# A change to a kernel

A Trainium2 kernel in raw Bass. Each change is traced through the code before it is run; then its result is given, and at the end why.

## The inputs

From the reference program:

~~~python
D_MODEL = 2048
BATCH = 1
SEQ = 256
DEPTH = 1
DEC_BATCH = 8
DEC_SEQ = 4
PAST_LEN = 2048
PAGE_SIZE = 128
N_BRANCH = 3
BRANCH_W = 3 * D_MODEL // 8
DK_A = 128
DV_A = 128
H_A = BRANCH_W // DV_A
CONV_W = 4
CHUNK_A = 64
DK_B = 64
DV_B = 128
H_B = BRANCH_W // DV_B
GLA_RANK = 16
GLA_NORMALIZER = 16.0
CHUNK_B = 16
N_C = 64
H_C = BRANCH_W // N_C
DECAY_LORA = 64
AAA_LORA = 64
GATE_LORA = 128
GN_EPS = 64e-5
D_FF = 5504
NORM_EPS = 1e-6
QKV_A = 2 * H_A * DK_A + H_A * DV_A
A_COLS = (QKV_A, H_A * DV_A, H_A, H_A)
B_COLS = (H_B * DK_B, H_B * DK_B, H_B * DV_B, H_B * DV_B, GLA_RANK)
C_COLS = (BRANCH_W, BRANCH_W, BRANCH_W, DECAY_LORA, AAA_LORA, GATE_LORA)
N_A = sum(A_COLS)
N_B = sum(B_COLS)
N_CC = sum(C_COLS)
N_GATE = N_BRANCH * D_MODEL
IN_COLS = (N_A, N_B, N_CC, N_GATE)
N_IN = sum(IN_COLS)
kernel_name = 'hybrid_gdn_gla_rwkv7_macaron_step'
~~~

The reference program's inputs, by name, type and shape:

~~~text
x_prompt: float32 [1, 256, 2048]
x_sample: float32 [8, 4, 2048]
state_gdn: float32 [1, 8, 6, 128, 128]
state_gdn_conv: float32 [1, 8, 3, 2304]
state_gla: float32 [1, 8, 6, 64, 128]
state_rwkv: float32 [1, 8, 12, 64, 64]
state_rwkv_shift: float32 [1, 8, 1, 2560]
w_in: float32 [1, 2048, 14108]
conv_a: float32 [1, 4, 2304]
a_log: float32 [1, 6]
dt_bias: float32 [1, 6]
gdn_norm: float32 [1, 128]
gla_gk_up: float32 [1, 16, 384]
gla_gk_bias: float32 [1, 384]
gla_norm: float32 [1, 128]
rwkv_mu: float32 [1, 2560]
rwkv_w0: float32 [1, 768]
rwkv_w_up: float32 [1, 64, 768]
rwkv_a0: float32 [1, 768]
rwkv_a_up: float32 [1, 64, 768]
rwkv_g_up: float32 [1, 128, 768]
rwkv_k_k: float32 [1, 768]
rwkv_k_a: float32 [1, 768]
rwkv_r_k: float32 [1, 768]
rwkv_ln_w: float32 [1, 768]
rwkv_ln_b: float32 [1, 768]
w_branch: float32 [1, 3, 768, 2048]
w_out: float32 [1, 2048, 2048]
norm_ff1: float32 [1, 2048]
w_ff1_up: float32 [1, 2048, 11008]
w_ff1_down: float32 [1, 5504, 2048]
norm_mix: float32 [1, 2048]
norm_ff2: float32 [1, 2048]
w_ff2_up: float32 [1, 2048, 11008]
w_ff2_down: float32 [1, 5504, 2048]
norm_final: float32 [2048]
~~~

## The kernel

This version passes the check below. Parts that the changes do not touch are left out, as marked.

~~~python
import math
from contextlib import ExitStack
import concourse.bass as bass
from concourse import mybir
F32 = mybir.dt.float32
F32R = mybir.dt.float32r
ALU = mybir.AluOpType
ACT = mybir.ActivationFunctionType
ADD, SUB, MUL = ALU.add, ALU.subtract, ALU.mult
P = 128
D = 2048
KD = D // P
TP, NSEQ, TS = 256, 8, 4
# ... lines 14 to 18 left out
BT = BW // P
# ... lines 20 to 26 left out
BLOCKS = ((0, 128, CP), (128, 128, CP), (256, 32, CS))
# ... lines 28 to 57 left out
    use, group = [0] * RING, 2
# ... lines 59 to 62 left out
        use = [u + p["times"] * c for u, c in zip(use, p["per"])]
# ... lines 64 to 73 left out
def build(nc, i, o):
    ctx = ExitStack()
    with ctx:
# ... lines 77 to 109 left out
        seqmask = fixed("seqmask", [32, NSEQ])
# ... lines 111 to 122 left out
        ybuf = ymap("ybuf", [P, 3 * BT, NT])
        YB, YA, YC = 0, BT, 2 * BT
# ... lines 125 to 142 left out
        ps = ctx.enter_context(nc.psum_tensor("ps", [P, 8, 512], F32))
# ... lines 144 to 304 left out
            def weave(units):
                for j, k in woven_units("pe", units):
                    name, it, s = WOVEN_SLOTS[j]
                    p, q, r = PLAN[name], s % RING, s % 4
                    if k == 0 and r == 0:
                        pe.wait_ge(acc_empty, p["group0"] + it * p["groups"] + s // 4)
                    if k == 0:
                        pe.wait_ge(lo_ready[q], use(p, s, it) + 2)
                    for c in range(2):
                        mm = three(ps[:, 6 + c, 0:NT], q, (2 * k + c) * P, xh[:, 4 * r + k, :],
                                   xl[:, 4 * r + k, :], r == 0 and k == 0, r == 3 and k == 3)
                    if k == 3:
                        mm.then_inc(multiplied[q], 1)
# ... lines 318 to 368 left out
        def act_program(act):
            def split(place):
# ... lines 371 to 373 left out
                act.activation(hi[:, q, :], raw[:, q, :], ACT.Copy).then_inc(hi_ready[q], 1)
            def phase(name):
                p = PLAN[name]
                size = {"up": 4, "do": p["n"], "br": 2}.get(name[0:2], 4)
                def body(it):
                    for s in range(p["n"]):
# ... lines 380 to 386 left out
                        if name.startswith("up"):
# ... lines 388 to 395 left out
                            act.activation(hidh[:, bass.ds(m, 1), :], prodt[:, 1:2, :],
                                           ACT.Copy).then_inc(hid_hi, 1)
# ... lines 398 to 401 left out
                        if name == "branch" and g % 3 == 2:
                            act.wait_ge(sem("gated"), it * 4 + 2 * (g // 3 + 1))
                            pair = bass.ds((it * 2 + g // 3) * 2, 2)
                            act.activation(xh[:, pair, :], merged[:, pair, :], ACT.Copy).then_inc(sem("merged_hi"), 1)
                turns(act, p, body, name == LAST)
            def weave(units):
                for j, k in woven_units("act", units):
                    name, it, s = WOVEN_SLOTS[j]
                    p, q = PLAN[name], s % RING
                    if k == 0:
                        split(ahead(p, s, it))
                    if k < 3 or s % 4 < 3:
                        continue
                    g = it * p["groups"] + s // 4
                    G = p["group0"] + g
                    n = G - PLAN["inA"]["group0"]
                    act.wait_ge(multiplied[q], use(p, s, it) + 2)
                    if n:
                        act.wait_ge(sem("kept_stored"), 16 * n)
                    else:
                        act.wait_ge(sem("consts"), 2)
                    if name == "inA":
                        act.activation(kept[:, :, GAP:SEQW], ps[:, 6:8, 0:TP], ACT.Copy)
                        act.activation(kept[:, :, SEQW:PW].rearrange("p c (b t) -> p c b t", t=GAP + TS)[:, :, :, GAP:],
                                       ps[:, 6:8, TP:NT].rearrange("p c (b t) -> p c b t", t=TS),
                                       ACT.Copy).then_inc(acc_empty, 1)
                        dst, src = projA[:, 2 * g:2 * g + 2, :], kept[:, :, :]
                    else:
                        act.activation(kept[:, :, 0:NT], ps[:, 6:8, 0:NT], ACT.Copy).then_inc(acc_empty, 1)
                        m = n - GROUPS_A
                        dst = (projB[:, 2 * m:2 * m + 2, :] if name != "gate" else
                               gatesD[:, g // 8, g % 8 * 2 * NT:(g % 8 * 2 + 2) * NT].rearrange("p (c t) -> p c t", c=2))
                        src = kept[:, :, 0:NT]
                    act.wait_ge(acc_empty, G + 1)
                    act.dma_start(dst, src).then_inc(sem("kept_stored"), 16)
# ... lines 437 to 453 left out
        def act_split(act, src, dst, n, done):
            for k in range(n):
                act.activation(dst[:, k, :], src[:, k, :], ACT.Copy).then_inc(done, 1)
        def act_setup(act):
            pass
        def act_norm(act, n):
# ... lines 460 to 464 left out
            def high(k):
                act.wait_ge(sem("normed_ready"), n * KD + k + 1)
                act.activation(xh[:, k, :], normed[:, k % 2, :], ACT.Copy).then_inc(sem("xn_hi"), 1)
# ... lines 468 to 574 left out
            def weave(units):
                for j, k in woven_units("dve", units):
                    name, it, s = WOVEN_SLOTS[j]
                    if k == 3:
                        split(ahead(PLAN[name], s, it))
# ... lines 580 to 654 left out
            def link(self, ins):
                self.n += 1
                ins.then_inc(sem(self.name), 1)
                self.eng.wait_ge(sem(self.name), self.n)
            def mark(self, ins, step):
                self.done[step] = self.done.get(step, 0) + 1
                ins.then_inc(sem(step), 1)
                if self.name != "pe_chain":
                    self.eng.wait_ge(sem(step), self.done[step])
            def need(self, step, by=1):
                self.needed[step] = self.needed.get(step, 0) + by
                self.eng.wait_ge(sem(step), self.needed[step])
# ... lines 667 to 673 left out
        proj = Map(arena0, y_c)("proj", [P, 24, PW])
        NEG = -math.exp(-0.5)
        def kind(b):
            t0, n, c = BLOCKS[b]
# ... lines 678 to 690 left out
        def maps_C(n, tag):
# ... lines 692 to 701 left out
            for k in ("kl", "bl", "rr", "aa"):
                t[k] = m(k + tag, [P, 3, n])
            for k in ("klT", "blT", "aT", "vT"):
# ... lines 705 to 707 left out
            for k in ("w", "zb", "nv", "z"):
                t[k] = (f if n == P else m)(k + tag, [P, 3, P])
            t["pl"] = m("pl" + tag, [P, 3, 8])
# ... lines 711 to 714 left out
            else:
                t["sd"] = m("sdC", [P, NSEQ, P])
                t["s0"] = m("s0C", [P, NSEQ, P])
# ... lines 718 to 723 stand in the diff
        wloraC = preC("wloraC", [P, BW])
        gupC = Map(y_c - BW * 4 - 64, y_c)("gupC", [P, BW])
# ... lines 726 to 737 left out
        def region(r, n, m, rows=None):
            rows = slice(0, n) if rows is None else rows
            return psf[rows, r * 1024:(r + 1) * 1024].rearrange("p (h t) -> p h t", t=P)[:, 0:6, 0:m]
# ... lines 741 to 744 left out
        def bc(ap, axis, size):
            ap = ap.unsqueeze(axis)
            shape = list(ap.shape)
            shape[axis] = size
            return ap.to_broadcast(shape)
# ... lines 750 to 837 left out
        U = dict(feat=6, hist=16, shift=60, rec=6, bfeat=4, lora=6, kk=8, prod=8, tok=2,
                 wz=2, z=1, scz=0, sco=2, s0t=1, ssz=1, sso=3, s8t=1, fin=4,
                 conv=4, head=8, gc=4, aprod=6, az=4, ascz=2, asco=3, assz=0, asso=2,
                 bgk=12, fin2=15, hn=12, afin=8, bfin=10, bprod=3, bsco=1, bsso=4)
# ... lines 842 to 883 left out
        def pe_mixC(pe, weave):
# ... lines 885 to 912 left out
            for b in range(3):
                m, n, c, nch, t0, _ = kind(b)
                t = tC[b // 2]
                for g in range(2):
                    p0 = 3 * g
# ... lines 918 to 954 left out
                    if n == P:
                        for j in range(nch):
# ... lines 957 to 962 left out
                            for p in range(3):
# ... lines 964 to 969 left out
                                pe.matmul(ps[:, 4, p * P:(p + 1) * P], t["blT"][u, p, :], t["z"][u, p, :], start=True, stop=False)
                                mm = pe.matmul(ps[:, 4, p * P:(p + 1) * P], t["klT"][u, p, :], t["vT"][u, p, :], start=False, stop=True)
# ... lines 972 to 980 left out
                    else:
                        for p in range(3):
                            e.eng.wait_ge(sem("C_sd"), 32 * (p0 + p + 1))
                            for k in range(NSEQ):
                                mm = pe.transpose(ps[:, k // 4, k % 4 * P:k % 4 * P + P], t["sd"][:, k, :], ident[:, :])
                            e.mark(mm, "C_s0t")
# ... lines 987 to 996 stand in the diff
                            e.need("ss_z_kept")
                            for par in range(2):
                                q, h = 3 * par + p, slice(64 * par, 64 * par + 64)
                                pe.matmul(ps[h, 5, 0:32], t["z"][0:32, p, h], t["qb"][0:32, q, :], start=True, stop=False, skip_group_check=True)
                                pe.matmul(ps[h, 5, 0:32], t["vT"][0:32, p, h], t["qk"][0:32, q, :], start=False, stop=True, skip_group_check=True)
# ... lines 1002 to 1009 stand in the diff
                            for k in range(NSEQ):
                                mm = pe.transpose(ps[:, k // 4, k % 4 * P:k % 4 * P + P], t["s0"][:, k, :], ident[:, :])
                            e.mark(mm, "C_s8t")
                            weave(U["s8t"])
# ... lines 1014 to 1016 left out
            for p in range(BT):
                mm = pe.matmul(ps[:, p, 0:NT], ones64[:, :], ybuf[:, YC + p, :], start=True, stop=True)
# ... lines 1019 to 1032 left out
            for p in range(BT):
                mm = pe.matmul(ps[:, p, 0:NT], gupC[:, p * P:(p + 1) * P], proj[:, 19, 0:NT], start=True, stop=True)
            e.mark(mm, "hn_sum")
# ... lines 1036 to 1041 stand in the diff
            rep = lambda k: v[:, :, :, k:k + 1].to_broadcast([P, tiles, nch, c])
            return v[:, :, :, 1:], v[:, :, :, 0:c], rep(c // 2), rep(c), v[:, :, :, c]
        def act_mixC(act, weave):
            e = on(act, "act_chain")
            e.need("last_turned")
            e.mark(act.activation(srowC[0:9, :], psf[0:9, 512:512 + N_C], ACT.Copy), "shift_rows")
            for k in range(20):
                m = (18, 19)[k] if k < 2 else k - 2
                e.need("shifted")
                e.link(act.activation(proj[:, m, 0:TP], shB[:, k % 2, 0:TP], ACT.Copy))
                e.mark(act.activation(proj[:, m, TP:NT].rearrange("p (b t) -> p b t", t=TS),
                                      shB[:, k % 2, TP:TP + NSEQ * 7].rearrange("p (b t) -> p b t", t=7)[:, :, GAP:],
                                      ACT.Copy), "compact")
# ... lines 1055 to 1069 left out
            for b in range(3):
                m, n, c, nch, t0, _ = kind(b)
                t = tC[b // 2]
                for g in range(2):
# ... lines 1074 to 1079 left out
                    act.activation(chunks(t["rr"][:, :, :], c), inc, ACT.Exp)
                    act.activation(chunks(t["aa"][:, :, :], c), exc, ACT.Exp)
                    e.mark(act.activation(t["pl"][:, :, 0:nch], last, ACT.Exp), "C_exps")
                    weave(U["feat"] + U["prod"])
                    e.need("C_tok")
                    for k, dst in enumerate(("klT", "blT", "aT", "vT")):
                        cp = act.activation(t[dst][0:n, :, :], ps[0:n, 2 + k, 0:3 * P].rearrange("p (h t) -> p h t", t=P), ACT.Copy)
                    e.mark(cp, "C_tok_kept")
                    weave(U["tok"] + sum(SOLVE[n]) + U["wz"] + U["z"])
                    if n == P:
                        for j in range(nch):
                            weave(U["scz"])
                            e.need("sc_os")
                            e.mark(act.activation(ybuf[:, YC + 3 * g:YC + 3 * g + 3, t0 + CP * j:t0 + CP * j + CP],
                                                  ps[:, 2, 0:3 * CP].rearrange("p (h t) -> p h t", t=CP), ACT.Copy), "sc_o_kept")
# ... lines 1095 to 1104 stand in the diff
        def act_norm_tail(e, act, tag, sq_):
            e.need("fin_eps")
            e.link(act.activation(sq_[:, :, :], sq_[:, :, :], ACT.Ln))
            e.mark(act.activation(sq_[:, :, :], sq_[:, :, :], ACT.Exp, scale=-0.5), "fin_rs")
        def dve_mixC(dve, weave):
# ... lines 1110 to 1155 left out
            for b in range(3):
                m, n, c, nch, t0, _ = kind(b)
# ... lines 1158 to 1161 left out
                for g in range(2):
                    p0 = 3 * g
                    inc, exc, mid, end, _ = cums(csC, p0, b)
                    C = lambda k: chunks(t[k][:, :, :], c)
                    A = lambda k: t[k][:, :, :]
                    e.link(dve.tensor_tensor(C("dm"), inc, mid, SUB))
                    e.link(dve.tensor_tensor(C("ai"), exc, mid, SUB))
                    e.mark(dve.tensor_tensor(C("kl"), end, inc, SUB), "diff")
                    e.need("C_exps")
                    r_, k_ = proj[:, p0:p0 + 3, t0:t0 + n], proj[:, 6 + p0:9 + p0, t0:t0 + n]
                    kk_, bb_ = kkC[:, p0:p0 + 3, t0:t0 + n], bbC[:, p0:p0 + 3, t0:t0 + n]
                    e.link(dve.tensor_tensor(A("ri"), r_, A("ri"), MUL))
                    e.link(dve.tensor_tensor(A("bi"), bb_, A("ki"), MUL))
                    e.link(dve.tensor_tensor(A("ki"), k_, A("ki"), MUL))
                    e.mark(dve.scalar_tensor_tensor(A("ai"), kk_, -1.0, A("ai"), MUL, MUL), "feat")
# ... lines 1177 to 1183 stand in the diff
                    for par in range(2):
                        q = slice(3 * par, 3 * par + 3)
                        mb = lambda k: bc(m[k][:, :], 1, 3)
# ... lines 1187 to 1191 left out
                        if par:
                            e.mark(ins, "mats")
# ... lines 1194 to 1197 left out
                    for par in range(2):
                        e.link(dve.tensor_tensor(t["qk"][0:n, 3 * par:3 * par + 3, :], parity(0, par, n, n), mb("ui"), MUL))
# ... lines 1200 to 1206 stand in the diff
                    e.mark(dve.tensor_copy(t["zb"][0:n, :, :], ps[0:n, 4, 0:3 * P].rearrange("p (h t) -> p h t", t=P)), "C_z_kept")
                    weave(U["z"])
                    if n == P:
                        for j in range(nch):
                            u = slice(CP * j, CP * j + CP)
                            e.need("sc_z")
                            e.mark(dve.tensor_tensor(t["z"][u, :, :], ps[u, 0, 0:3 * P].rearrange("p (h t) -> p h t", t=P),
                                                     t["zb"][u, :, :], ADD), "sc_z_kept")
                            for par in range(2):
                                h = slice(64 * par, 64 * par + 64)
                                e.link(dve.tensor_tensor(t["sw"][h, :, h], t["s"][h, g, :, h],
                                                         t["pl"][h, :, j:j + 1].to_broadcast([64, 3, 64]), MUL))
                            weave(U["scz"])
                            e.need("sc_os")
                            for par in range(2):
                                h = slice(64 * par, 64 * par + 64)
# ... lines 1223 to 1229 left out
                        if b == 1:
# ... lines 1231 to 1233 left out
                            for par in range(2):
                                h = slice(64 * par, 64 * par + 64)
# ... lines 1236 to 1241 left out
                    else:
                        for p in range(3):
                            e.need("C_s0t")
# ... lines 1245 to 1263 stand in the diff
                            if p0 + p:
                                dve.wait_ge(sem("C_so8_stored"), p0 + p)
                            for par in range(2):
                                h = slice(64 * par, 64 * par + 64)
# ... lines 1268 to 1272 left out
                            weave(U["s8t"])
# ... lines 1274 to 1276 left out
            Y = ybuf[:, YC:YC + 6, :]
# ... lines 1278 to 1307 left out
        sqA = preA("sqA", [P, BT, NT])
        def maps_A(n, tag):
# ... lines 1310 to 1316 stand in the diff
            t["eg"] = (al if n == P else m)("eg" + tag, [P, 6, n])
            for k in ("kb", "kd", "vb"):
# ... lines 1319 to 1323 left out
            t["pl"] = m("pl" + tag, [P, 6, 8])
# ... lines 1325 to 1327 left out
            else:
                for k in range(2):
# ... lines 1330 to 1335 stand in the diff
        sqG = finA("sqG", [P, BT, NT])
        zgG = finA("zgG", [P, BT, NT])
# ... lines 1338 to 1360 left out
        def sample_states(pool, e, stored, t, count, tag, src, dst):
            def load(h):
                pool.dma_start(t["s0", h % 2][:, :, :], src(h)).then_inc(sem(f"{tag}_s0_{h % 2}"), 16)
            load(0)
            load(1)
            for h in range(count):
                e.need("s_new")
                pool.dma_start(dst(h), t["s0", h % 2][:, :, :]).then_inc(sem("out_stored"), 16)
# ... lines 1369 to 1374 left out
        def pe_mixA(pe, weave):
# ... lines 1376 to 1395 left out
            for b in range(3):
                m, n, c, nch, t0, _ = kind(b)
# ... lines 1398 to 1408 left out
                for h in range(6):
                    q_, k_ = proj[:, h, cols], proj[:, 6 + h, cols]
# ... lines 1411 to 1425 left out
                if n == P:
                    for j in range(nch):
                        u = slice(CP * j, CP * j + CP)
# ... lines 1429 to 1433 left out
                        for h in range(6):
                            oc = slice(h * CP, (h + 1) * CP)
                            pe.matmul(ps[:, 4, oc], t["s"][:, h, :], proj[:, h, t0 + CP * j:t0 + CP * j + CP], start=True, stop=False)
# ... lines 1437 to 1442 left out
                else:
                    for h in range(6):
# ... lines 1445 to 1453 stand in the diff
                        e.mark(pe.transpose(ps[0:32, 4, 0:P], t["zT"][:, :], ident[:, :]), "ss_zt")
                        e.need("ss_z_kept")
                        pe.matmul(ps[:, 5, 0:32], t["z"][0:32, h, :], t["dt"][0:32, h, :], start=True, stop=True)
                        for k in range(2):
                            mm = pe.matmul(ps[:, k, :].rearrange("p (b v) -> p b v", v=P), t["kd"][0:32, h, :],
                                           t["um"][:, 4 * k:4 * k + 4, :], start=True, stop=True)
# ... lines 1460 to 1463 left out
            pe_head_norm(e, pe, "A", sqG)
# ... lines 1465 to 1470 left out
        def act_mixA(act, weave):
# ... lines 1472 to 1490 left out
            for b in range(3):
                m, n, c, nch, t0, _ = kind(b)
# ... lines 1493 to 1497 left out
                act.activation(t["eg"][:, :, :], region(1, n, n, slice(0, P)), ACT.Exp)
                act.activation(t["pl"][:, :, 0:nch], region(1, n, n, slice(0, P)).rearrange("p h (j t) -> p h j t", t=c)[:, :, :, c - 1], ACT.Exp)
# ... lines 1500 to 1504 left out
                if n == P:
                    for j in range(nch):
                        weave(U["ascz"])
                        e.need("sc_os")
                        e.mark(act.activation(ybuf[:, YA:YA + 6, t0 + CP * j:t0 + CP * j + CP],
                                              ps[:, 4, 0:6 * CP].rearrange("p (h t) -> p h t", t=CP), ACT.Copy), "sc_o_kept")
# ... lines 1511 to 1518 stand in the diff
            e.link(act.activation(zgG[:, :, 0:TP], proj[:, 18:24, GAP:SEQW], ACT.Silu))
            for h in range(6):
                e.link(act.activation(zgG[:, h, TP:NT].rearrange("p (b t) -> p b t", t=TS),
                                      proj[:, 18 + h, SEQW:PW].rearrange("p (b t) -> p b t", t=7)[:, :, GAP:], ACT.Silu))
            act_norm_tail(e, act, "A", sqG)
            weave(U["afin"])
        def dve_mixA(dve, weave):
# ... lines 1526 to 1568 left out
            for b in range(3):
                m, n, c, nch, t0, _ = kind(b)
# ... lines 1571 to 1591 left out
                e.link(dve.tensor_tensor(T("dd"), region(1, n, n), bc(R("gc"), 2, n), SUB))
# ... lines 1593 to 1596 left out
                e.link(dve.tensor_tensor(T("dt"), T("dt"), bc(m["ui"][:, :], 1, 6), MUL))
                e.link(dve.tensor_tensor(T("dd"), T("dd"), bc(R("nb"), 2, n), MUL))
                e.link(dve.tensor_tensor(T("m16"), T("dd"), bc(m["l16"][:, :], 1, 6), MUL))
                if n == P:
                    e.link(dve.tensor_tensor(T("off"), T("dd"), bc(m["off"][:, :], 1, 6), MUL))
                e.link(dve.tensor_tensor(R("nb"), R("nb"), R("gc"), MUL))
                e.need("A_prod")
                e.link(dve.tensor_tensor(T("m16"), region(0, n, n), T("m16"), MUL))
                if n == P:
                    e.link(dve.tensor_tensor(T("off"), region(0, n, n), T("off"), MUL))
                e.link(dve.tensor_tensor(T("dt"), region(1, n, n), T("dt"), MUL))
# ... lines 1608 to 1620 stand in the diff
                    for j in range(nch):
                        u = slice(CP * j, CP * j + CP)
                        e.need("sc_z")
                        e.mark(dve.tensor_tensor(t["z"][u, :, :], region(0, n, P, u), t["zb"][u, :, :], ADD), "sc_z_kept")
                        s, sw = t["s"][:, :, :], t["sw"][:, :, :]
                        e.link(dve.tensor_tensor(sw, s, t["pl"][:, :, j:j + 1].to_broadcast([P, 6, P]), MUL))
                        weave(U["ascz"])
                        e.need("sc_os")
                        e.mark(dve.tensor_tensor(s, region(1, P, P), sw, ADD), "sc_s_kept")
                        weave(U["asco"])
# ... lines 1631 to 1646 stand in the diff
            dve.wait_ge(sem("s_stored"), 1)
            dve.nop().then_inc(sem("A_fin"), 1)
            dve_head_norm(e, dve, "A", sqG, zgG[:, :, :], YA, R_GDN)
            weave(U["afin"])
            dve.nop().then_inc(sem("mixer_done"), 1)
        def dve_head_norm(e, dve, tag, sq_, gate, y0, gain, meanwhile=None):
            Y = ybuf[:, y0:y0 + 6, :]
# ... lines 1654 to 1670 left out
        def maps_B(n, tag):
            m = Map(startB, y_at)
            t = {"qk": m("qk" + tag, [P, 6, n])}
            for k in ("dm", "ri", "ki", "kl", "rr"):
                t[k] = m(k + tag, [P, 3, n])
            t["klT"] = m("klT" + tag, [P, 3, P])
            t["vT"] = m("vT" + tag, [P, 6, P])
            t["pl"] = m("pl" + tag, [P, 3, 8])
            if n == P:
                t["s"] = m("sB", [P, 3, P])
                t["sw"] = m("swB", [P, 3, P])
            else:
# ... lines 1683 to 1688 stand in the diff
        def pool_B(pool, e, stored):
            pool.wait_ge(sem("mixer_done"), 2)
# ... lines 1691 to 1703 left out
        def pe_mixB(pe, weave):
# ... lines 1705 to 1712 left out
            for b in range(3):
                m, n, c, nch, t0, _ = kind(b)
# ... lines 1715 to 1729 left out
                if n == P:
                    for j in range(nch):
                        u = slice(CP * j, CP * j + CP)
                        for par in range(2):
                            h = slice(64 * par, 64 * par + 64)
                            for p in range(3):
                                q, oc = 3 * par + p, slice(p * CP, (p + 1) * CP)
                                pe.matmul(ps[:, par, oc], t["s"][h, p, :], t["rr"][h, p, u], start=True, stop=False)
                                pe.matmul(ps[:, par, oc], t["vT"][u, 2 * p + par, :], t["qk"][u, q, u], start=False, stop=True)
                                mm = pe.matmul(ps[h, 3, p * P:(p + 1) * P], t["klT"][u, p, h], t["vT"][u, 2 * p + par, :], start=True, stop=True)
# ... lines 1740 to 1742 left out
                        e.need("sc_o_kept")
                else:
# ... lines 1745 to 1755 stand in the diff
                            h = slice(64 * par, 64 * par + 64)
                            for k in range(2):
                                mm = pe.matmul(ps[h, 4 + k, :].rearrange("p (b v) -> p b v", v=P), t["klT"][0:32, p, h],
                                               t["vm"][:, par, 4 * k:4 * k + 4, :], start=True, stop=True)
                        e.mark(mm, "B_ss_os")
# ... lines 1761 to 1765 left out
        def act_mixB(act, weave):
# ... lines 1767 to 1771 left out
            for b in range(3):
                m, n, c, nch, t0, _ = kind(b)
# ... lines 1774 to 1779 left out
                act.activation(chunks(t["rr"][:, :, :], c), inc, ACT.Exp)
                e.mark(act.activation(t["pl"][:, :, 0:nch], last, ACT.Exp), "B_exps")
                weave(U["bfeat"])
                e.need("B_prod")
                act.activation(t["klT"][0:n, :, :], ps[0:n, 2, 0:3 * P].rearrange("p (h t) -> p h t", t=P), ACT.Copy)
                e.mark(act.activation(t["vT"][0:n, :, :], region(2, n, P), ACT.Copy), "B_tok_kept")
                weave(U["bprod"])
                if n == P:
                    for j in range(nch):
                        e.need("sc_os")
                        for par in range(2):
                            ins = act.activation(ybuf[:, YB + par:YB + 6:2, t0 + CP * j:t0 + CP * j + CP],
                                                 ps[:, par, 0:3 * CP].rearrange("p (h t) -> p h t", t=CP), ACT.Copy)
                        e.mark(ins, "sc_o_kept")
# ... lines 1794 to 1803 stand in the diff
            e.link(act.activation(proj[:, 12:18, 0:NT], proj[:, 12:18, 0:NT], ACT.Silu))
            split_y(act, Y_ORDER[0:2 * BT])
# ... lines 1806 to 1810 left out
        def split_y(act, tiles):
            for k in tiles:
                act.activation(yh[:, k, :], ybuf[:, k, :], ACT.Copy).then_inc(sem("y_hi"), 1)
        def dve_mixB(dve, weave):
# ... lines 1815 to 1824 left out
            for p in range(3):
                for c, lo_, hi_, s0, s1 in ((CP, 0, lead, 0, TP), (CS, lead, CW, TP, NT)):
                    e.link(dve.tensor_scalar(padB[:, lo_:hi_].rearrange("p (j t) -> p j t", t=c + 1)[:, :, 1:],
                                             gxB[:, p, s0:s1].rearrange("p (j t) -> p j t", t=c), 1.0 / 16, None, MUL))
                e.link(dve.tensor_tensor_scan(csB[:, p, :], notlead[:, :], padB[:, :], 0.0, MUL, ADD))
            e.link(dve.memset(tB[0]["s"][:, :, :], 0.0))
            for b in range(3):
                m, n, c, nch, t0, _ = kind(b)
# ... lines 1833 to 1839 left out
                C = lambda k: chunks(t[k][:, :, :], c)
                A = lambda k: t[k][:, :, :]
                e.link(dve.tensor_tensor(C("dm"), inc, mid, SUB))
                e.mark(dve.tensor_tensor(C("kl"), end, inc, SUB), "diff")
# ... lines 1844 to 1850 stand in the diff
                e.need("B_prod")
                for par in range(2):
                    ins = dve.tensor_tensor(t["qk"][0:n, 3 * par:3 * par + 3, :], parity(0, par, n, n), bc(m["ui"][:, :], 1, 3), MUL)
                    if par:
                        e.mark(ins, "mats")
# ... lines 1856 to 1859 left out
                if n == P:
                    for j in range(nch):
                        s, sw = t["s"][:, :, :], t["sw"][:, :, :]
                        e.link(dve.tensor_tensor(sw, s, t["pl"][:, :, j:j + 1].to_broadcast([P, 3, P]), MUL))
# ... lines 1864 to 1866 left out
                else:
                    for p in range(3):
                        for par in range(2):
                            ins = dve.tensor_tensor(t["vm"][:, par, :, :], bc(t["vT"][0:32, 2 * p + par, :], 1, NSEQ), bc(seqmask[:, :], 2, P), MUL)
                            if par:
                                e.mark(ins, "B_vm")
# ... lines 1873 to 1883 stand in the diff
                            if par:
                                e.mark(ins, "ss_s_kept")
# ... lines 1886 to 1890 left out
            def rest(k0, k1):
                for k in range(k0, k1):
                    y = Y_ORDER[k]
                    dve.wait_ge(sem("y_hi"), k + 1)
                    dve.tensor_tensor(yl[:, y, :], ybuf[:, y, :], yh[:, y, :].bitcast(F32), SUB).then_inc(sem("y_ready"), 1)
            dve_head_norm(e, dve, "B", sqB, proj[:, 12:18, 0:NT], YB, R_GLA, rest)
# ... lines 1897 to 1984 left out
    arrays, ins, outs = {}, {}, {}
# ... lines 1986 to 1988 left out
        ins[name] = nc.dram_tensor(f"in_{name}", a.shape, mybir.dt.from_np(a.dtype), kind="ExternalInput").ap()
# ... lines 1990 to 1994 left out
~~~

## The check

Each version is built for the chip and then run in the instruction-level simulator with its race detector on. The run must end, and the outputs must be finite and agree with the reference within bounds. A version can fail by a data race, a semaphore race, a deadlock, NaN or inf, wrong values, a read of memory that it has not written, or a refusal by the build. The simulator fills memory that was never written with NaN and refuses most reads of bytes that still belong to an earlier tile.

## Change 1, to the kernel above

~~~diff
--- before.py
+++ after.py
@@ -718,6 +718,7 @@
                 t["um"] = m("umC", [32, NSEQ, P])
                 t["vm"] = m("vmC", [32, NSEQ, P])
                 t["zT"] = m("zTC", [P, 32])
+                t["wr"] = m("wrC", [P, 3, 2 * 32])
                 t["so8"] = m("so8C", [P, NSEQ, 64])
             return t
         preC = Map(startC, y_c)
@@ -987,10 +988,13 @@
                             weave(U["s0t"])
                             e.need("C_s0_kept")
                             for k in range(NSEQ):
-                                u = slice(TS * k, TS * k + TS)
-                                pe.matmul(ps[:, 2, u], t["s0"][:, k, :], t["w"][:, p, u], start=True, stop=True)
-                                mm = pe.matmul(ps[:, 3, u], t["s0"][:, k, :], t["rr"][:, p, u], start=True, stop=True)
+                                u = slice(2 * TS * k, 2 * TS * k + 2 * TS)
+                                mm = pe.matmul(ps[:, 2, u], t["s0"][:, k, :], t["wr"][:, p, u], start=True, stop=True)
                             e.mark(mm, "ss_z")
+                            e.need("ss_v_kept")
+                            for k in range(2):
+                                out = ps[:, k, :].rearrange("p (b v) -> p b v", v=P)
+                                pe.matmul(out, t["klT"][0:32, p, :], t["vm"][:, 4 * k:4 * k + 4, :], start=True, stop=False)
                             weave(U["ssz"])
                             e.need("ss_zT_kept")
                             e.mark(pe.transpose(ps[0:32, 4, 0:P], t["zT"][:, :], ident[:, :]), "ss_zt")
@@ -1002,8 +1006,7 @@
                             for k in range(2):
                                 four = slice(4 * k, 4 * k + 4)
                                 out = ps[:, k, :].rearrange("p (b v) -> p b v", v=P)
-                                pe.matmul(out, t["blT"][0:32, p, :], t["um"][:, four, :], start=True, stop=False)
-                                mm = pe.matmul(out, t["klT"][0:32, p, :], t["vm"][:, four, :], start=False, stop=True)
+                                mm = pe.matmul(out, t["blT"][0:32, p, :], t["um"][:, four, :], start=False, stop=True)
                             e.mark(mm, "ss_os")
                             weave(U["sso"])
                             e.need("ss_s_kept")
@@ -1036,6 +1039,12 @@
             weave(U["fin"])
         def chunks(ap, c):
             return ap.rearrange("p h (j t) -> p h j t", t=c)
+        def seqs(ap):
+            return ap.rearrange("p (b t) -> p b t", t=TS)
+        def pairs(ap):
+            return ap.rearrange("p (b w t) -> p b w t", w=2, t=TS)
+        def pairs3(ap, k):
+            return ap.rearrange("p h (b w t) -> p h b w t", w=2, t=TS)[:, :, :, k, :]
         def cums(cs, p0, b, tiles=3):
             _, n, c, nch, _, c0 = kind(b)
             v = cs[:, p0:p0 + tiles, c0:c0 + nch * (c + 1)].rearrange("p h (j t) -> p h j t", t=c + 1)
@@ -1095,10 +1104,7 @@
                             weave(U["sco"])
                     else:
                         for p in range(3):
-                            weave(U["s0t"])
-                            e.need("ss_z")
-                            e.mark(act.activation(ybuf[:, YC + 3 * g + p, t0:t0 + n], ps[:, 3, 0:32], ACT.Copy), "ss_o_kept")
-                            weave(U["ssz"] + U["sso"] + U["s8t"])
+                            weave(U["s0t"] + U["ssz"] + U["sso"] + U["s8t"])
             weave(U["rec"] + U["fin"])
             act_norm_tail(e, act, "C", sqF)
             weave(U["fin2"] + 2 * U["fin"])
@@ -1177,7 +1183,10 @@
                     e.need("C_exps")
                     e.link(dve.tensor_tensor(A("bl"), bb_, A("kl"), MUL))
                     e.link(dve.tensor_tensor(A("kl"), k_, A("kl"), MUL))
-                    e.link(dve.tensor_tensor(A("rr"), r_, A("rr"), MUL))
+                    if n == P:
+                        e.link(dve.tensor_tensor(A("rr"), r_, A("rr"), MUL))
+                    else:
+                        e.link(dve.tensor_tensor(pairs3(t["wr"][:, :, :], 1), chunks(r_, TS), C("rr"), MUL))
                     e.link(dve.scalar_tensor_tensor(A("aa"), kk_, -1.0, A("aa"), MUL, MUL))
                     weave(U["feat"] + U["prod"])
                     e.need("C_prod")
@@ -1200,7 +1209,11 @@
                     e.need("so_mt")
                     dve_solve(dve, t, n, weave)
                     e.need("wz")
-                    e.link(dve.tensor_copy(t["w"][:, :, 0:n], ps[:, 0, :].rearrange("p (h t) -> p h t", t=P)[:, 0:3, 0:n]))
+                    w_ = ps[:, 0, :].rearrange("p (h t) -> p h t", t=P)[:, 0:3, 0:n]
+                    if n == P:
+                        e.link(dve.tensor_copy(t["w"][:, :, 0:n], w_))
+                    else:
+                        e.link(dve.tensor_copy(pairs3(t["wr"][:, :, :], 0), chunks(w_, TS)))
                     e.mark(dve.tensor_copy(t["nv"][0:n, :, :], ps[0:n, 2, 0:3 * P].rearrange("p (h t) -> p h t", t=P)), "wz_kept")
                     weave(U["wz"])
                     e.need("C_z")
@@ -1245,19 +1258,19 @@
                             e.mark(dve.tensor_copy(t["s0"][:, :, :], psf[:, 0:1024].rearrange("p (b v) -> p b v", v=P)), "C_s0_kept")
                             weave(U["s0t"])
                             dve.nop().then_inc(sem("C_sd_used"), 1)
+                            sm = bc(seqmask[:, :], 2, P)
+                            e.mark(dve.tensor_tensor(t["vm"][:, :, :], bc(t["vT"][0:32, p, :], 1, NSEQ), sm, MUL), "ss_v_kept")
                             e.need("ss_z")
-                            e.mark(dve.tensor_copy(t["zT"][:, :], ps[:, 2, 0:32]), "ss_zT_kept")
+                            e.mark(dve.tensor_copy(seqs(t["zT"][:, :]), pairs(ps[:, 2, 0:64])[:, :, 0, :]), "ss_zT_kept")
+                            e.link(dve.tensor_copy(seqs(ybuf[:, YC + p0 + p, t0:t0 + n]), pairs(ps[:, 2, 0:64])[:, :, 1, :]))
+                            e.link(dve.tensor_tensor(t["s0"][:, :, :], t["s0"][:, :, :], bc(t["pl"][:, p, :], 2, P), MUL))
                             e.need("ss_zt")
                             e.link(dve.tensor_tensor(t["z"][0:32, p, :], ps[0:32, 4, 0:P], t["zb"][0:32, p, :], ADD))
-                            sm = bc(seqmask[:, :], 2, P)
-                            e.link(dve.tensor_tensor(t["um"][:, :, :], bc(t["z"][0:32, p, :], 1, NSEQ), sm, MUL))
-                            e.mark(dve.tensor_tensor(t["vm"][:, :, :], bc(t["vT"][0:32, p, :], 1, NSEQ), sm, MUL), "ss_z_kept")
+                            e.mark(dve.tensor_tensor(t["um"][:, :, :], bc(t["z"][0:32, p, :], 1, NSEQ), sm, MUL), "ss_z_kept")
                             weave(U["ssz"] + U["sso"])
                             e.need("ss_os")
-                            e.link(dve.tensor_tensor(t["s0"][:, :, :], t["s0"][:, :, :], bc(t["pl"][:, p, :], 2, P), MUL))
                             e.mark(dve.tensor_tensor(t["s0"][:, :, :], psf[:, 0:1024].rearrange("p (b v) -> p b v", v=P),
                                                      t["s0"][:, :, :], ADD), "ss_s_kept")
-                            e.need("ss_o_kept")
                             yy = ybuf[:, YC + p0 + p, t0:t0 + n]
                             e.link(dve.tensor_tensor(yy, ps[:, 5, 0:32], yy, ADD))
                             e.need("C_s8t")
@@ -1310,7 +1323,7 @@
             m = Map(startA, y_a)
             t = recur_tiles(m, n, tag, 6, ("dt",))
             al = Map(startA, y_a)
-            for k in ("w", "zb", "z"):
+            for k in ("w", "zb", "z") if n == P else ("zb", "z"):
                 t[k] = (al if n == P else m)(k + tag, [P, 6, P])
             for k in ("gb", "dd"):
                 t[k] = (al if n == P else m)(k + tag, [P, 6, P])
@@ -1330,6 +1343,7 @@
                     t["s0", k] = m(f"s0A{k}", [P, NSEQ, P])
                 t["um"] = m("umA", [32, NSEQ, P])
                 t["zT"] = m("zTA", [P, 32])
+                t["wr"] = m("wrA", [P, 6, 2 * 32])
             return t
         tA = [maps_A(P, "Ap"), maps_A(32, "As")]
         finA = Map(startA, y_a)
@@ -1445,9 +1459,8 @@
                         pe.wait_ge(sem(f"A_s0_{h % 2}"), 16 * (h // 2 + 1))
                         s0 = t["s0", h % 2]
                         for k in range(NSEQ):
-                            u = slice(TS * k, TS * k + TS)
-                            pe.matmul(ps[:, 2, u], s0[:, k, :], t["w"][:, h, u], start=True, stop=True)
-                            mm = pe.matmul(ps[:, 3, u], s0[:, k, :], proj[:, h, t0 + TS * k:t0 + TS * k + TS], start=True, stop=True)
+                            u = slice(2 * TS * k, 2 * TS * k + 2 * TS)
+                            mm = pe.matmul(ps[:, 2, u], s0[:, k, :], t["wr"][:, h, u], start=True, stop=True)
                         e.mark(mm, "ss_z")
                         weave(U["assz"])
                         e.need("ss_zT_kept")
@@ -1511,8 +1524,6 @@
                         weave(U["asco"])
                 else:
                     for h in range(6):
-                        e.need("ss_z")
-                        e.mark(act.activation(ybuf[:, YA + h, t0:t0 + n], ps[:, 3, 0:32], ACT.Copy), "ss_o_kept")
                         weave(U["assz"] + U["asso"])
             weave(U["afin"])
             e.need("A_fin")
@@ -1608,13 +1619,20 @@
                 e.link(dve.tensor_tensor(t["kb"][0:n, :, :], region(2, n, P), bc(R("nb"), 2, P), MUL))
                 e.link(dve.tensor_tensor(t["kd"][0:n, :, :], region(2, n, P), bc(R("gd"), 2, P), MUL))
                 q_ = proj[:, 0:6, t0:t0 + n]
-                e.mark(dve.tensor_tensor(q_, q_, t["eg"][:, :, :], MUL), "mats")
+                if n == P:
+                    e.mark(dve.tensor_tensor(q_, q_, t["eg"][:, :, :], MUL), "mats")
+                else:
+                    e.mark(dve.tensor_tensor(pairs3(t["wr"][:, :, :], 1), chunks(q_, TS), chunks(t["eg"][:, :, :], TS), MUL), "mats")
                 weave(U["aprod"])
                 e.need("so_mt")
                 e.link(dve.tensor_tensor(t["vb"][0:n, :, :], region(0, n, P), bc(R("be"), 2, P), MUL))
                 dve_solve(dve, t, n, weave)
                 e.need("wz")
-                e.link(dve.tensor_copy(t["w"][:, :, 0:n], region(0, n, n, slice(0, P))))
+                w_ = region(0, n, n, slice(0, P))
+                if n == P:
+                    e.link(dve.tensor_copy(t["w"][:, :, 0:n], w_))
+                else:
+                    e.link(dve.tensor_copy(pairs3(t["wr"][:, :, :], 0), chunks(w_, TS)))
                 e.mark(dve.tensor_copy(t["zb"][0:n, :, :], region(1, n, P)), "wz_kept")
                 weave(U["az"])
                 if n == P:
@@ -1631,16 +1649,16 @@
                 else:
                     for h in range(6):
                         e.need("ss_z")
-                        e.mark(dve.tensor_copy(t["zT"][:, :], ps[:, 2, 0:32]), "ss_zT_kept")
+                        e.mark(dve.tensor_copy(seqs(t["zT"][:, :]), pairs(ps[:, 2, 0:64])[:, :, 0, :]), "ss_zT_kept")
+                        e.link(dve.tensor_copy(seqs(ybuf[:, YA + h, t0:t0 + n]), pairs(ps[:, 2, 0:64])[:, :, 1, :]))
+                        s0 = t["s0", h % 2][:, :, :]
+                        e.link(dve.tensor_tensor(s0, s0, bc(t["pl"][:, h, :], 2, P), MUL))
                         e.need("ss_zt")
                         e.link(dve.tensor_tensor(t["z"][0:32, h, :], ps[0:32, 4, 0:P], t["zb"][0:32, h, :], ADD))
                         e.mark(dve.tensor_tensor(t["um"][:, :, :], bc(t["z"][0:32, h, :], 1, NSEQ), bc(seqmask[:, :], 2, P), MUL), "ss_z_kept")
                         weave(U["assz"] + U["asso"])
                         e.need("ss_os")
-                        s0 = t["s0", h % 2][:, :, :]
-                        e.link(dve.tensor_tensor(s0, s0, bc(t["pl"][:, h, :], 2, P), MUL))
                         e.mark(dve.tensor_tensor(s0, psf[:, 0:1024].rearrange("p (b v) -> p b v", v=P), s0, ADD), "s_new")
-                        e.need("ss_o_kept")
                         yy = ybuf[:, YA + h, t0:t0 + n]
                         e.mark(dve.tensor_tensor(yy, ps[:, 5, 0:32], yy, ADD), "ss_s_kept")
             weave(U["afin"])
@@ -1683,6 +1701,7 @@
                 for k in range(2):
                     t["s0", k] = m(f"s0B{k}", [P, NSEQ, P])
                 t["vm"] = m("vmB", [32, 2, NSEQ, P])
+                t["rr2"] = m("rr2B", [P, 3, 2 * 32])
             return t
         tB = [maps_B(P, "Bp"), maps_B(32, "Bs")]
         sqB = Map(startB, y_at)("sqB", [P, BT, NT])
@@ -1745,11 +1764,12 @@
                     for p in range(3):
                         pe.wait_ge(sem(f"B_s0_{p % 2}"), 16 * (p // 2 + 1))
                         s0 = t["s0", p % 2]
+                        for k in range(NSEQ):
+                            u = slice(2 * TS * k, 2 * TS * k + 2 * TS)
+                            mm = pe.matmul(ps[:, 0, u], s0[:, k, :], t["rr2"][:, p, u], start=True, stop=True)
+                        e.mark(mm, "B_ss_z")
                         for par in range(2):
-                            h, q = slice(64 * par, 64 * par + 64), 3 * par + p
-                            for k in range(NSEQ):
-                                u = slice(TS * k, TS * k + TS)
-                                pe.matmul(ps[:, par, u], s0[h, k, :], t["rr"][h, p, u], start=True, stop=True)
+                            q = 3 * par + p
                             pe.matmul(ps[:, 2 + par, 0:32], t["vT"][0:32, 2 * p + par, :], t["qk"][0:32, q, :], start=True, stop=True)
                         e.need("B_vm")
                         for par in range(2):
@@ -1794,10 +1814,6 @@
                         weave(U["bsco"])
                 else:
                     for p in range(3):
-                        e.need("B_ss_os")
-                        for par in range(2):
-                            ins = act.activation(ybuf[:, YB + 2 * p + par, t0:t0 + n], ps[:, par, 0:32], ACT.Copy)
-                        e.mark(ins, "B_ss_o")
                         weave(U["bsso"])
             weave(U["bfin"])
             e.need("B_fin")
@@ -1844,7 +1860,14 @@
                 e.need("B_exps")
                 q_, k_ = proj[:, 0:3, t0:t0 + n], proj[:, 3:6, t0:t0 + n]
                 e.link(dve.scalar_tensor_tensor(A("ri"), q_, 64 ** -0.5, A("ri"), MUL, MUL))
-                e.link(dve.scalar_tensor_tensor(A("rr"), q_, 64 ** -0.5, A("rr"), MUL, MUL))
+                if n == P:
+                    e.link(dve.scalar_tensor_tensor(A("rr"), q_, 64 ** -0.5, A("rr"), MUL, MUL))
+                else:
+                    e.link(dve.memset(t["rr2"][:, :, :], 0.0))
+                    for par in range(2):
+                        h = slice(64 * par, 64 * par + 64)
+                        e.link(dve.scalar_tensor_tensor(pairs3(t["rr2"][h, :, :], par), chunks(proj[h, 0:3, t0:t0 + n], TS), 64 ** -0.5,
+                                                        chunks(t["rr"][h, :, :], TS), MUL, MUL))
                 e.link(dve.tensor_tensor(A("ki"), k_, A("ki"), MUL))
                 e.mark(dve.tensor_tensor(A("kl"), k_, A("kl"), MUL), "feat")
                 weave(U["bfeat"])
@@ -1873,11 +1896,13 @@
                             else:
                                 e.link(ins)
                         weave(U["bsso"])
-                        e.need("B_ss_os")
+                        e.need("B_ss_z")
                         s0 = t["s0", p % 2][:, :, :]
                         e.link(dve.tensor_tensor(s0, s0, bc(t["pl"][:, p, :], 2, P), MUL))
+                        for par in range(2):
+                            e.link(dve.tensor_copy(seqs(ybuf[:, YB + 2 * p + par, t0:t0 + n]), pairs(ps[:, 0, 0:64])[:, :, par, :]))
+                        e.need("B_ss_os")
                         e.mark(dve.tensor_tensor(s0, psf[:, 2048:3072].rearrange("p (b v) -> p b v", v=P), s0, ADD), "s_new")
-                        e.need("B_ss_o")
                         for par in range(2):
                             yy = ybuf[:, YB + 2 * p + par, t0:t0 + n]
                             ins = dve.tensor_tensor(yy, ps[:, 2 + par, 0:32], yy, ADD)
~~~

### Trace

1. Hunks in order.
- maps_C (32-token branch): new `wr` [P,3,64], 768 bytes per partition.
- pe_mixC: one matmul per sequence into bank 2, 8 columns wide; new wait `ss_v_kept`; the klT×vm matmuls open banks 0 and 1 early; blT×um closes them.
- Helpers `seqs`, `pairs`, `pairs3`.
- act_mixC: `ss_z` wait and `ss_o_kept` mark removed; weave units summed.
- dve_mixC: half 1 of `wr` from r·rr, half 0 from w; vm moved before `ss_z`; two copies from bank 2; s0·pl moved up; `ss_o_kept` wait gone.
- maps_A: `w` dropped for 32 tokens, `wr` [P,6,64] added.
- pe/act/dve_mixA: the same packing in bank 2, ACT copy removed.
- maps_B: `rr2` [P,3,64]. pe/act/dve_mixB: bank 0 only, new `B_ss_z`, `B_ss_o` gone.

2. Layout of the pair. `pairs3(..., k)` splits 64 columns as (b=8, w=2, t=4). PE takes `u = slice(2 * TS * k, 2 * TS * k + 2 * TS)`: k=0 gives 0:8, k=3 gives 24:32, k=7 gives 56:64. So each u holds w in the first four columns and q in the next four. The output in bank 2 has the same layout, and `pairs(ps[:, 2, 0:64])[:, :, 0, :]` reads [P,8,4] against `seqs(t["zT"])` [P,8,4]. Index 1 goes to ybuf. Values agree with the old banks 2 and 3.

3. Is all of `wr` written before PE reads it? In C, half 1 is `tensor_tensor(pairs3(wr,1), chunks(r_,TS), C("rr"), MUL)`, linked, and half 0 is linked before the `wz_kept` mark. PE later passes `C_s0_kept`, which DVE marks after both. In A, half 1 carries `mats` and half 0 precedes `wz_kept`; the printed A lines before `ss_z` do not show PE's wait, since lines 1411 to 1425 are left out. However, the old `t["w"]` was covered by exactly the same `wz_kept` position, and half 1 precedes it on DVE through its own wait. Both halves therefore stand where the old w write stood.

4. C, banks 0 and 1. PE transposes sd into them (k//4 is 0 or 1), marks `C_s0t`; DVE copies 0:1024 to s0 and marks `C_s0_kept`. PE waits that, runs `ss_z`, waits `ss_v_kept`, then writes klT×vm with start=True, stop=False. DVE has finished reading. Do the bits survive until um? Between come a transpose to bank 4, matmuls to bank 5, and weave matmuls to banks 6 and 7. The Trainium skill's PSUM page says a first matmul clears only its own 2 KiB bank on the written quadrants, so banks 0 and 1 keep their bits. Each opening matmul covers 4×128 = 512 columns, so the closing one adds everywhere. The sum is kl·v + bl·u as before.

5. Could `ss_v_kept` deadlock? PE for p=0: `C_s0t`, weave s0t, wait `C_s0_kept`, mark `ss_z`, wait `ss_v_kept`. DVE: wait `C_s0t`, mark `C_s0_kept`, weave s0t, vm, mark `ss_v_kept`, wait `ss_z`. Neither signal sits behind the other's wait, and the weave order matches. Marks and needs are one per p per g: 1, 3 and 6 at first, middle and last. It closes.

6. vm overwritten too early? For p=1, DVE writes vm after `C_s0t` number 2. The earlier klT×vm was issued before the um matmul carrying `ss_os`, which DVE waited. The tensor engine page states that matmuls complete in program order, so the read is over. vT for p was waited through PE: the `wz` result that DVE needed uses the token tiles that ACT marked with `C_tok_kept`.

7. s0·pl moved up. The readers of the unscaled s0 are the eight `ss_z` matmuls (`B_ss_z` in B), with the mark on the last; DVE waits that mark first. In A and B the load arrives by DMA, PE waits `A_s0_x` or `B_s0_x` and then marks, so DVE is ordered after the load. pl comes from ACT before `C_exps` in C and before `B_exps` in B, both waited. In A the mark after pl lies in left-out lines 1500 to 1504; the eg consumer on DVE must already follow ACT there.

8. Bank 2 read twice. The second copy runs after the `ss_zT_kept` mark, while PE may transpose into bank 4 and write bank 5 and 0/1. No printed PE write to bank 2 occurs before the next trip. In C that trip starts after `e.need("ss_s_kept")`, which DVE marks after the linked ybuf copy. In A the corresponding wait is in left-out lines 1460 to 1463, yet DVE's own reads of banks 0, 1 and 5 also finish at `ss_s_kept`.

9. Removed ACT waits. `ss_o_kept` and `B_ss_o` lose marks and the DVE needs in the same diff; no other printed line waits on either. Did they order anything else? In C, ACT at b=2, g=1 rewrites rr and pl by Exp. Without `ss_z` ACT could run ahead; DVE's `diff` mark feeds those Exps, and DVE at g=1 comes after all `ss_os` waits of g=0. The line that waits `diff` is in 1074 to 1079, unprinted. DVE's final read of ACT-written ybuf columns follows `C_exps` of b=2, which ACT issues after its last `sc_o_kept`. In A and B the tail of ACT waits `A_fin` and `B_fin`.

10. B arithmetic and order. `rr2` is zeroed, then par 0 fills partitions 0:64 in slot 0, par 1 fills 64:128 in slot 1. A full 128-row product with s0 gives each head only its half; the zero half multiplies finite loaded state. DVE reads `[:, :, par, :]` from bank 0 into head 2p+par. PE: `B_ss_z`, banks 2 and 3, wait `B_vm`, banks 4 and 5, `B_ss_os`. DVE: `B_vm`, weave, wait `B_ss_z`, scale, copies, wait `B_ss_os`. No cycle. Bank 0 is read only while PE writes 2 to 5 or, in the weave, 6 and 7.

11. Operand legality. Tensor copies and multiplies have one PSUM input at most and fp32 outputs. The half-partition `scalar_tensor_tensor` has all operands starting at the same partition, 0 or 64, so no quadrant mismatch. Its views have three free dims [3,8,4]; is that too many? The scalar page says the three 3-D pattern layout carries no immediate, and this instruction has one. Yet each operand folds: rr2 steps 64 and 8 with counts 3 and 8 merge to 24 by 4, proj is 3 by 32, rr is 96. Whether the builder folds them, and the instruction's own limit, the Trainium skill does not say. This remains an open risk, not a finding.

12. Dropped key and space. `t["w"]` for 32 tokens in A has its printed write and reads replaced; 1536 bytes net are freed (3072 against 1536). C and B grow 768 bytes; the totals cannot be formed from the printed lines.

13. Weighing. No printed line gives a certain failure. The remaining risks are a build refusal over the 3-free-dim `scalar_tensor_tensor` or over space, then an unseen wait. The riskiest new access is the early klT×vm into banks 0 and 1, closed by `e.need("C_s0_kept")` and `e.need("ss_v_kept")` ahead of it and by the um matmul with start=False. The forecast is a pass.

Verdict before the run: it passes the check (chance of passing: 76 in 100).

### Result

The version passed the check. It also gave the right result on a Trainium2 chip.

## Why change 1 passed

A near version failed with a data race:

~~~text
PsumBankConflict: PSUM bank conflict (core 0): Activation READ(ps) and the earlier DVE READ(ps) both use PSUM bank 2, partitions 0-31, and nothing orders them: the earlier instruction is DVE instruction #1030 and engine Activation is only synchronized with DVE instructions through #1028.
Prior Instruction I-7389 : DVE TensorCopy wait:S[ss_z]>=1 out=[dt.float32@zTC_164_set:[[32, 128], [1, 32]]] in=[dt.float32@ps_set+1024:[[4096, 128], [8, 8], [1, 4]]]  update:S[ss_zT_kept]++1
[cut]
~~~

From that version to this one (the hunks that bear on the fault; 3 others are left out):

~~~diff
--- before.py
+++ after.py
@@ -1105,8 +1105,5 @@
                     else:
                         for p in range(3):
-                            weave(U["s0t"])
-                            e.need("ss_z")
-                            e.mark(act.activation(seqs(ybuf[:, YC + 3 * g + p, t0:t0 + n]), pairs(ps[:, 2, 0:64])[:, :, 1, :], ACT.Copy), "ss_o_kept")
-                            weave(U["ssz"] + U["sso"] + U["s8t"])
+                            weave(U["s0t"] + U["ssz"] + U["sso"] + U["s8t"])
             weave(U["rec"] + U["fin"])
             act_norm_tail(e, act, "C", sqF)
@@ -1266,4 +1263,5 @@
                             e.need("ss_z")
                             e.mark(dve.tensor_copy(seqs(t["zT"][:, :]), pairs(ps[:, 2, 0:64])[:, :, 0, :]), "ss_zT_kept")
+                            e.link(dve.tensor_copy(seqs(ybuf[:, YC + p0 + p, t0:t0 + n]), pairs(ps[:, 2, 0:64])[:, :, 1, :]))
                             e.link(dve.tensor_tensor(t["s0"][:, :, :], t["s0"][:, :, :], bc(t["pl"][:, p, :], 2, P), MUL))
                             e.need("ss_zt")
@@ -1274,5 +1272,4 @@
                             e.mark(dve.tensor_tensor(t["s0"][:, :, :], psf[:, 0:1024].rearrange("p (b v) -> p b v", v=P),
                                                      t["s0"][:, :, :], ADD), "ss_s_kept")
-                            e.need("ss_o_kept")
                             yy = ybuf[:, YC + p0 + p, t0:t0 + n]
                             e.link(dve.tensor_tensor(yy, ps[:, 5, 0:32], yy, ADD))
@@ -1528,6 +1525,4 @@
                 else:
                     for h in range(6):
-                        e.need("ss_z")
-                        e.mark(act.activation(seqs(ybuf[:, YA + h, t0:t0 + n]), pairs(ps[:, 2, 0:64])[:, :, 1, :], ACT.Copy), "ss_o_kept")
                         weave(U["assz"] + U["asso"])
             weave(U["afin"])
@@ -1656,4 +1651,5 @@
                         e.need("ss_z")
                         e.mark(dve.tensor_copy(seqs(t["zT"][:, :]), pairs(ps[:, 2, 0:64])[:, :, 0, :]), "ss_zT_kept")
+                        e.link(dve.tensor_copy(seqs(ybuf[:, YA + h, t0:t0 + n]), pairs(ps[:, 2, 0:64])[:, :, 1, :]))
                         s0 = t["s0", h % 2][:, :, :]
                         e.link(dve.tensor_tensor(s0, s0, bc(t["pl"][:, h, :], 2, P), MUL))
@@ -1664,5 +1660,4 @@
                         e.need("ss_os")
                         e.mark(dve.tensor_tensor(s0, psf[:, 0:1024].rearrange("p (b v) -> p b v", v=P), s0, ADD), "s_new")
-                        e.need("ss_o_kept")
                         yy = ybuf[:, YA + h, t0:t0 + n]
                         e.mark(dve.tensor_tensor(yy, ps[:, 5, 0:32], yy, ADD), "ss_s_kept")
~~~

The riskiest move is packing both products into bank 2. Before the change DVE read `ps[:, 2, 0:32]` and ACT read `ps[:, 3, 0:32]`, both after `ss_z`; separate banks protected them. Now `pairs(ps[:, 2, 0:64])` holds both halves in one bank. In C the passing version reads half 0 and then half 1 on DVE, the second as `e.link(dve.tensor_copy(seqs(ybuf[:, YC + p0 + p, t0:t0 + n]), ...))`, and ACT no longer reads either half. A does the same.

The near version left half 1 to ACT, with only `e.need("ss_z")` before it. The message names DVE #1030, the copy into `zTC_164` that waits on `ss_z`, and an Activation read of bank 2 ordered only through #1028. The ACT line is cut from the message; it is likely the `YC` copy marked `ss_o_kept`. Both reads hang on the same PE mark, and nothing orders one against the other.

The deciding rule comes from the message and the PSUM page, which agree: two engines on one bank and quadrant collide, read against read included. On a chip the page gives `PSUM_COLLISION` and mostly wrong data; for the near version that is not run. The A copy had the same pattern. The near version's lines for B are not printed, and the message names only bank 2.

PE's next write of bank 2 in C waits on `ss_s_kept`, marked after both copies.

The trace in hindsight. The forecast was right. Step 8 came nearest: it places both bank 2 reads before `ss_s_kept` and checks them against PE writes. It never asks whether ACT and DVE could read that bank together, the fault of the near version; step 9 treats the removed ACT waits only as lost ordering. So the pass was reached without naming its main risk.

One detail of step 8 is false: PE cannot write bank 5 while the second copy runs, since it first waits `ss_z_kept`, which DVE marks after that linked copy; the slip is harmless. The recounted sizes hold: 768 bytes each for `wrC` and `rr2B`, and 3072 against 1536 in A.

The build settles step 11's doubt about the `pairs3` operands of `scalar_tensor_tensor` and step 12's space. Steps 3, 7, 8 and 9 lean partly on left-out lines; the chip result agrees with them.

To carry over. When a change packs results from separate PSUM banks into one, list every engine that reads each half: two engines that read the same quadrant of that bank, released by the same semaphore, now need an order between them, or one engine must do both reads.
